# A change to a kernel

A Trainium2 kernel in raw Bass. Each change is traced through the code before it is run; then its result is given, and at the end why.

## The inputs

From the reference program:

~~~python
D_MODEL = 1024
BATCH = 1
SEQ = 1024
DEPTH = 1
DEC_BATCH = 8
DEC_SEQ = 4
PAST_LEN = 8192
PAGE_SIZE = 128
HEAD_DIM = 64
N_HEADS = 8
D_ATTN = N_HEADS * HEAD_DIM
D_CONV = D_MODEL - D_ATTN
CONV_WIDTH = 3
WINDOWS = (128, 512, 2048)
DILATIONS = (1, 4, 16)
MAX_WINDOW = max(WINDOWS)
Q_BLOCK = 128
D_IN = 3 * D_ATTN + 3 * D_CONV
D_FF = -(-8 * D_MODEL // (3 * 256)) * 256
RMS_EPS = 1e-6
ATTN_SCALE = HEAD_DIM ** -0.5
NEG_INF = -1e30
kernel_name = "hymba_longnet_shortconv_step"
_drawn_inputs = setup_inputs
def setup_inputs(seed: int = 0) -> dict:
    key = jax.random.key(seed)
    ks = jax.random.split(key, 16)
    f32 = jnp.float32
    n_buf = min(MAX_WINDOW, PAST_LEN)
    def nrm(k, shape, scale):
        return jax.random.normal(k, shape, f32) * scale
    return {
        'x_prompt': nrm(ks[0], (BATCH, SEQ, D_MODEL), 1.0),
        'x_sample': nrm(ks[1], (DEC_BATCH, DEC_SEQ, D_MODEL), 1.0),
        'state_attn_k': nrm(ks[2], (DEPTH, DEC_BATCH, n_buf, N_HEADS, HEAD_DIM), 1.0),
        'state_attn_v': nrm(ks[3], (DEPTH, DEC_BATCH, n_buf, N_HEADS, HEAD_DIM), 1.0),
        'state_conv': nrm(ks[4], (DEPTH, DEC_BATCH, CONV_WIDTH - 1, D_CONV), 1.0),
        'norm_mix_g': 1.0 + nrm(ks[5], (DEPTH, D_MODEL), 0.01),
        'w_in': nrm(ks[6], (DEPTH, D_MODEL, D_IN), D_MODEL ** -0.5),
        'w_conv': nrm(ks[7], (DEPTH, CONV_WIDTH, D_CONV), CONV_WIDTH ** -0.5),
        'w_out': nrm(ks[8], (DEPTH, D_ATTN + D_CONV, D_MODEL), (D_ATTN + D_CONV) ** -0.5),
        'norm_ffn_g': 1.0 + nrm(ks[9], (DEPTH, D_MODEL), 0.01),
        'w_gate': nrm(ks[10], (DEPTH, D_MODEL, D_FF), D_MODEL ** -0.5),
        'w_up': nrm(ks[11], (DEPTH, D_MODEL, D_FF), D_MODEL ** -0.5),
        'w_down': nrm(ks[12], (DEPTH, D_FF, D_MODEL), D_FF ** -0.5),
        'norm_final_g': 1.0 + nrm(ks[13], (D_MODEL,), 0.01),
    }
def setup_inputs(seed=0):
    import zlib
    import numpy as np
    out = dict(_drawn_inputs(seed))
    spreads = {}
    factors = {'norm_mix_g': 3.827,
     'norm_ffn_g': 39.864,
     'norm_final_g': 30.028,
     'state_attn_k': 2.942,
     'state_attn_v': 3.572}
    for name, (base, spread) in spreads.items():
        noise = np.random.default_rng([zlib.crc32(name.encode()), seed]).standard_normal(out[name].shape)
        drawn = base * np.exp(spread * noise) if base else spread * noise
        out[name] = __import__('jax').numpy.asarray(drawn.astype(out[name].dtype))
    for name, factor in factors.items():
        out[name] = (out[name] * factor).astype(out[name].dtype)
    return out
~~~

## The kernel

This version passes the check below. Parts that the changes do not touch are left out, as marked.

~~~python
from contextlib import ExitStack
import numpy as np
import concourse.bass as bass
from concourse import mybir
F32 = mybir.dt.float32
F32R = mybir.dt.float32r
I32 = mybir.dt.int32
I16 = mybir.dt.int16
ALU = mybir.AluOpType
ACT = mybir.ActivationFunctionType
AX = mybir.AxisListType
P = 128
D = 1024
KT = D // P
PROMPT = 1024
NB, NT = 8, 4
SAMP = NB * NT
TOK = PROMPT + SAMP
# ... lines 19 to 29 left out
HT = TOK // 2
QC = TOK // 4
SLOPE = [2.0 ** -(h + 1) for h in range(HEADS)]
FAR = 1536
KEYS = 4 * FAR // 16 + PAST - FAR
# ... lines 35 to 52 left out
def build(nc, xT, w, gains, taps, conv_state, state_k, state_v, yT, kT, v_out, conv_tail):
    with ExitStack() as ctx:
# ... lines 55 to 58 left out
        with nc.sbuf_tensor("qk_place", [P, KT * TOK], F32R) as qk_place:
# ... lines 60 to 62 left out
        ident = sb("ident", [P, P])
# ... lines 64 to 67 left out
        with nc.sbuf_tensor("late", [P, 2, KT, TOK], F32) as late:
            pass
        with nc.sbuf_tensor("combo", [P, 2, 4, 4 * HT], F32R) as combo:
# ... lines 71 to 73 left out
        with nc.sbuf_tensor("early", [P, 2, 4, TOK], F32) as early:
            pass
        with nc.sbuf_tensor("combo_b", [P, 2, 2, 4 * HT], F32R) as combo_b:
# ... lines 77 to 82 left out
        with ExitStack() as ffn:
            def over(name, shape, dt=F32):
                return ffn.enter_context(nc.sbuf_tensor(name, shape, dt))
            with nc.sbuf_tensor("third", [P, 8 * HT], F32) as third:
                pass
            combo_c = over("combo_c", [P, 2, 4 * HT], F32R)
            with nc.sbuf_tensor("norms", [P, 3, 4, HT], F32) as norms:
# ... lines 90 to 94 left out
        with nc.sbuf_tensor("v_buf", [P, 2, 2048], F32) as v_buf:
# ... lines 96 to 128 left out
        s3_f, y22 = (early[:, 1, 2 * x:2 * x + 2, :].rearrange("p k t -> p (k t)").rearrange("p (k t) -> p k t", k=4)
# ... lines 130 to 137 left out
        region = {"a": late[:, :, :, :].rearrange("p a k t -> p (a k t)"),
                  "b": early[:, :, :, :].rearrange("p a k t -> p (a k t)"),
# ... lines 140 to 143 left out
        def place(at, n=1):
            return region[at[0]][:, HT * at[1]:HT * (at[1] + n)]
# ... lines 146 to 153 left out
        wide = [place(at)[:, P * i:P * i + P] for at in (("c", 6), ("b", 15)) for i in range(3)]
        r_in, r_in2 = early[:, 0, 3, :], early[:, 1, 3, :]
# ... lines 156 to 161 left out
        v_low = early[0:SAMP, 0, 1, 0:512]
# ... lines 163 to 175 left out
        def parts(t, at):
            return t[:, at:at + 1024].rearrange("p (x n) -> p x n", x=2)
# ... lines 178 to 187 left out
        p_turn = [[v_buf[:, b, :].rearrange("p (k t) -> p k t", k=KT) for b in range(2)],
                  [late_p[:, 2048 * b:2048 * b + 2048].rearrange("p (k t) -> p k t", k=KT) for b in range(2)]]
        recip = [q_blk[:, t, 0:4, :].rearrange("p b x -> p (b x)") for t in range(4)]
        o_mixed = [s_turn[:, 4 + 2 * b:6 + 2 * b, :].rearrange("p a t -> p (a t)") for b in range(2)]
        def prow(t, h):
            i = t % KT
            n = P * (i + 1)
            if i == 0:
                return out32[:, :, :].rearrange("p a t -> p (a t)")[:, 1024 + P * h:1024 + P * h + P]
            if i == 1:
                return s_turn[:, 2 * h:2 * h + 2, :].rearrange("p a t -> p (a t)")
            base, room = ((3840, 768), (0, 896), (1792, 1024))[(i - 2) % 3]
            return resid[:, base + room * h:base + room * h + n]
        ps = ctx.enter_context(nc.psum_tensor("ps", [P, 8, 512], F32))
# ... lines 202 to 225 left out
        spread = sem("spread")
        conv_lo, q_zeroed = sem("conv_lo"), sem("q_zeroed")
# ... lines 228 to 232 left out
        scored, turned, pv_done = sem("scored"), sem("turned"), sem("pv_done")
# ... lines 234 to 236 left out
        exped, act_copied, mix_hi = sem("exped"), sem("act_copied"), sem("mix_hi")
# ... lines 238 to 249 left out
        dve_copied, mixed, mix_lo = sem("dve_copied"), sem("mixed"), sem("mix_lo")
# ... lines 251 to 259 left out
        def cols(c):
            return slice(CH * c, CH * (c + 1))
        def half(h):
            return slice(HT * h, HT * (h + 1))
        def quarter(c):
            return slice(QC * c, QC * (c + 1))
        def two_banks(b):
            return ps[:, b:b + 2, 0:QC]
        def slots(pos, n=1):
            return slice(512 * (pos % SLOTS), 512 * (pos % SLOTS) + 512 * n)
# ... lines 270 to 274 left out
        def split_ready(eng, key):
            if key in DVE_LOWS:
                eng.wait_ge(dve_split, DVE_LOWS.index(key) + 1)
# ... lines 278 to 293 left out
        def step_through(eng, s):
            i, k = divmod(s, HK)
# ... lines 296 to 303 left out
            else:
                eng.wait_ge(down_low, n - 2 * POOL_STEPS + 1)
        def down_weights(s):
            if s in EXTRA_NO:
                at = EXTRA[EXTRA_NO[s]][1]
                return [exact[at[0]][:, HT * (at[1] + x):HT * (at[1] + x) + 512] for x in range(2)]
            return w_hi_row[:, slots(DOWN_POS + RING_NO[s])], w_lo_row[:, slots(DOWN_POS + RING_NO[s])]
        def down_moving(s):
            if s in EXTRA_NO:
                at = EXTRA[EXTRA_NO[s]][0]
                return [exact[at[0]][:, HT * (at[1] + x):HT * (at[1] + x + 1)] for x in range(2)]
            return [t[:, HT * (RING_NO[s] % SLOTS):HT * (RING_NO[s] % SLOTS + 1)] for t in (hid_hi, hid_lo)]
        def down_words(s):
            return down_raw[AT[s] % DOWN_RAWS]
        def down_source(s):
            i, k = divmod(s, HK)
            return place(HOME[DOWN_FROM[DOWN_PRODUCTS[i]]][k])
        def piece_ready(eng, name, k):
            eng.wait_ge(part_in_a[name][k // 4], 16)
        def out_half(product, m):
# ... lines 324 to 335 stand in the diff
                if slot is not None or u >= STAGE:
                    sp.wait_ge(w_split, 2 * (u - STAGE) + 2)
                s = u % STAGE if slot is None else slot
                sp.dma_start(w_stage[:, s, :], w[u]).then_inc(w_in[s], 16)
            sp.dma_start(g_sb[:, :, :], gains).then_inc(x_in[0], 16)
            sp.dma_start(res[:, 0, :], xT[:, 0, :]).then_inc(x_in[0], 16)
            sp.dma_start(w_stage[:, 0, 0:256], w[0][:, 0:256]).then_inc(part_in, 16)
            sp.dma_start(res[:, 1, :], xT[:, 1, :]).then_inc(x_in[1], 16)
            sp.dma_start(w_stage[:, 0, 256:1024], w[0][:, 256:1024]).then_inc(w_in[0], 16)
            for k in range(2, KT):
                sp.dma_start(res[:, k, :], xT[:, k, :]).then_inc(x_in[k], 16)
            sp.dma_start(taps_sb[:, :, :], taps).then_inc(consts_in, 16)
            sp.dma_start(cst_sb[:, :, :, :], conv_state).then_inc(consts_in, 16)
            for u in range(1, 4):
                unit(u)
            def load_keys(m):
                b, hp = divmod(m, 4)
                if m >= 2:
                    sp.wait_ge(s_scored, m - 1)
                sp.dma_start(k_ring[m % 2][:, :, SAMP * (1 - b):SAMP * (1 - b) + KEYS],
                             state_k[hp, :, 4 * b:4 * b + 4, :]).then_inc(k_ld[m % 2], 16)
            def load_values(n):
                b, i = divmod(n, KBLK)
# ... lines 359 to 361 left out
            def store_parts(j):
                n, c = QK_ORDER[j]
                tk = slice(CH * c, min(CH * c + CH, PROMPT))
# ... lines 365 to 368 left out
            for u in range(QK_UNITS):
# ... lines 370 to 379 left out
                if u in FIRST_KEYS_BEHIND:
                    sp.wait_ge(raw_lo, KT)
                    sp.wait_ge(sq_done, KT)
                    load_keys(FIRST_KEYS_BEHIND.index(u))
            store_parts(QK_JOBS - 1)
            for i in range(V_JOBS):
                j, (tt, vb) = QK_JOBS + i, divmod(i, 2)
# ... lines 387 to 392 left out
                if vb and tt in SCORES_BEHIND:
                    load_keys(SCORES_BEHIND.index(tt) + 2)
# ... lines 395 to 421 left out
            def load_part(place_, unit_, second, arrived):
                at = 512 if second else 0
                sp.dma_start(f32(place_), qk_d[unit_, :, :, at:at + 512].rearrange("x p t -> p x t")).then_inc(arrived, 16)
            def load_queries(g):
                if g:
                    sp.wait_ge(scored, KT * (g - 1) + 4)
                load_part(st_q[0], g, False, q_first_in)
            def load_keys_first(g):
                if g >= 2:
                    sp.wait_ge(scored, KT * (g - 1))
                load_part(st_k[g % 2], 4 + g, False, k_first_in[g % 2])
            def load_second(g):
                if g:
                    sp.wait_ge(scored, KT * g if g > 1 else 5)
# ... lines 436 to 467 left out
            sp.wait_ge(turned, fills_through(STEPS))
# ... lines 469 to 475 left out
            def load_gate(i):
                if i < STAGE:
                    sp.wait_ge(w_split, 2 * (FFN0 - STAGE + i) + 2)
                elif i >= RAWS:
# ... lines 480 to 502 left out
            def load_down(n):
                s = STEP_ORDER[n]
                i, k = divmod(s, HK)
# ... lines 506 to 590 left out
        def _(pool):
            chain = Chain(pool, pool_chain)
            chain(pool.memset(ident[:, :], 0.0))
            pool.memset(ones[:, :], 1.0).then_inc(made, 1)
            chain(pool.affine_select(out=ident[:, :], in_=ident[:, :], compare_op=ALU.not_equal, fill=1.0,
                                     base=0, pattern=[[-1, P]], channel_multiplier=1))
            def split(u, slot, stage, arrived, released, hi=None, lo=None):
                pool.wait_ge(w_in[stage], arrived)
                if u == OUT0:
                    pool.wait_ge(scored, KT)
                if released is not None:
                    pool.wait_ge(job_done, released)
                    pool.tensor_tensor(gate_cell[:, 0:1], ones[:, 0:1], ones[:, 0:1], ALU.mult)
                hi, lo = (w_hi[:, slot, :], w_lo[:, slot, :]) if hi is None else (hi, lo)
# ... lines 605 to 641 left out
            def conv_low(p):
                pool.wait_ge(conv_hi, p + 1)
                pool.tensor_tensor(pair_lo[:, p, :], acc_c, f32(pair_hi[:, p, :]), ALU.subtract).then_inc(conv_lo, 1)
# ... lines 645 to 648 left out
            def spread_reciprocals(t):
# ... lines 650 to 652 left out
                if t >= 4:
                    pool.wait_ge(turned, rec_fill((t - 4) // 2) + 1)
                x = 2 * (t % 4)
                pool.tensor_copy(recip[t % 4].rearrange("p (h d) -> p h d", h=2),
                                 row_rec[:, x:x + 2].unsqueeze(2).broadcast_to([P, 2, HD])).then_inc(spread, 1)
            def mixed_low(u):
                g, q = u // 4, 256 * (u % 4)
                pool.wait_ge(mix_hi, u + 1)
                pool.tensor_tensor(act_lo[:, g, q:q + 256], o_mixed[u % 2], f32(act_hi[:, g, q:q + 256]),
# ... lines 662 to 664 left out
            for t in range(2, STEPS):
# ... lines 666 to 672 left out
            for u in range(STEPS // 2 - 3, STEPS // 2):
# ... lines 674 to 704 left out
            pool.wait_ge(pv_done, STEPS // 2)
# ... lines 706 to 749 left out
        def _(pe):
# ... lines 751 to 757 left out
            def tile_job(bank, c, slot):
                for k in range(KT):
                    mm = three_pass(ps[:, bank, 0:CH], slot, k, slice(P * k, P * k + P),
# ... lines 761 to 764 left out
            for k in range(KT):
# ... lines 766 to 768 left out
                for c in range(NC):
                    mm = three_pass(ps[:, IN_BANK + c, 0:CH], 0, k, slice(P * k, P * k + P),
# ... lines 771 to 797 left out
            def sample_scores(m):
                b, hp = divmod(m, 4)
# ... lines 800 to 809 left out
            def sample_turn(b):
                first, own = SAMP * (1 - b), KEYS * b
                pe.wait_ge(s_exped, b + 1)
                for i in range(KBLK):
                    mm = pe.transpose(ps[:, i // 4, P * (i % 4):P * (i % 4) + P],
                                      s_row[:, first + P * i:first + P * i + P], ident[:, :])
                pe.transpose(ps[0:SAMP, 1, 384:512], s_row[:, own:own + SAMP], ident[:, :]).then_inc(s_turned, 1)
# ... lines 817 to 824 left out
            def sample_values(n):
                b, i = divmod(n, KBLK)
# ... lines 827 to 837 left out
            def own_values():
                pe.wait_ge(own_copied, 2)
                for k in range(KT):
                    u, wc = k // 2, slice(512 * (k % 2), 512 * (k % 2) + 512)
# ... lines 842 to 844 left out
            for tt in range(VT - 1):
                tk = slice(P * tt, P * tt + P)
# ... lines 847 to 850 left out
                for k in range(KT):
# ... lines 852 to 854 left out
                    wc = slice(512 * (k % 2), 512 * (k % 2) + 512)
# ... lines 856 to 860 left out
                if tt in SCORES_BEHIND:
                    sample_scores(SCORES_BEHIND.index(tt))
            pe.wait_ge(val_copied, 2 * (VT - 7) + 2)
            own_values()
            def scores(t):
                g, i = divmod(t, KT)
                n = P * (i + 1)
                if i == 0:
                    pe.wait_ge(q_first_in, 16 * (g + 1))
                    pe.wait_ge(k_first_in[g % 2], 16 * (g // 2 + 1))
                if i == 4:
                    pe.wait_ge(second_in, 32 * (g + 1))
                if t == 0:
                    pe.wait_ge(s_copied, 6)
                    pe.wait_ge(s_kept, 2)
                if t:
                    pe.wait_ge(biased, 2 * banks_last_used(t) + 2)
                queries = st_q[0] if i < 4 else st_q[1] if g else q_begin
                for x, half in enumerate(sorted(score_halves(t))):
                    width = max(256, min(n - 512 * x, 512))
                    keys = (k_second if g else k_begin) if x else st_k[g % 2]
                    for y, z in ((0, 0), (0, 1), (1, 0)):
                        for h in range(2):
                            r = slice(HD * h, HD * h + HD)
# ... lines 885 to 909 stand in the diff
                half = (i + 1) // 2
                if u == 0 and part == 0:
                    pe.wait_ge(b_used, 12)
                if part == 0:
                    pe.wait_ge(v_in[g % 2], 16 * (g // 2 + 1))
                    pe.wait_ge(act_copied, copied_through(2 * u + 1, 0))
                    if copied_through(2 * u + 1, 1):
                        pe.wait_ge(dve_copied, copied_through(2 * u + 1, 1))
                    if u:
                        pe.wait_ge(mixed, u)
                for k in range(half * part, half * part + half):
                    qs = slice(P, 256) if k == i else slice(0, 256)
                    for h in range(2):
                        r = slice(HD * h, HD * h + HD)
                        mm = pe.matmul(ps[r, 7, qs], st_v[g % 2][:, k, r], p_turn[h][u % 2][:, k, qs],
                                       start=(k == 0), stop=(k == i))
                if part:
                    mm.then_inc(pv_done, 1)
            def out_job(j):
                n, c = OUT_ORDER[j]
                unit_ready(OUT0 + n)
                if j < 2:
                    pe.wait_ge(biased, 2 * STEPS)
                if j >= OUT_BANKS:
                    pe.wait_ge(h_done, j - OUT_BANKS + 1)
                if j == 2:
                    pe.wait_ge(act_copied, copied_through(STEPS, 0))
                    pe.wait_ge(dve_copied, copied_through(STEPS - 1, 1))
                slot = n if n < RING else n - 5
                w_n = late_units[n - 3] if n in (3, 4) else (w_hi[:, slot, :], w_lo[:, slot, :])
                out = ps[:, j % OUT_BANKS, 0:QC]
                for i, k in enumerate((4, 5, 6, 7, 0, 1, 2, 3)):
                    hi, lo = (act_hi, act_lo) if k < 4 else (pair_hi, pair_lo)
                    if k == 3 and n == 0:
                        pe.wait_ge(mix_lo, min(STEPS // 2 - 2 + c, STEPS // 2))
                    wk, tk = slice(P * k, P * k + P), quarter(c)
                    pe.matmul(out, w_n[0][:, wk], hi[:, k % 4, tk], start=(i == 0), stop=False)
                    pe.matmul(out, w_n[0][:, wk], lo[:, k % 4, tk], start=False, stop=False)
                    mm = pe.matmul(out, w_n[1][:, wk], hi[:, k % 4, tk], start=False, stop=(i == KT - 1))
                mm.then_inc(job_done, 1)
            def conv_bank_free(cj):
# ... lines 951 to 958 left out
                p, r = divmod(before, 9)
                pe.wait_ge((h_copied, c_used, b_used)[r // NC], NC * p + r % NC + 1)
            def last_conv_part(x):
                for k in (2 * x, 2 * x + 1):
                    mm = three_pass(ps[:, conv_bank(CONV_JOBS - 1), 0:CH], (CONV_UNITS - 1) % RING, k,
                                    slice(P * k, P * k + P), act_hi[:, k, cols(NC - 1)], act_lo[:, k, cols(NC - 1)],
# ... lines 965 to 967 left out
            for cj in range(CONV_JOBS - 1):
                n, c = divmod(cj, NC)
# ... lines 970 to 978 left out
                if cj in VALUES_BEHIND:
                    sample_values(VALUES_BEHIND.index(cj))
# ... lines 981 to 984 left out
                    sample_channels(0)
                if cj == 17:
                    sample_turn(1)
                if cj == 19:
                    sample_own_values(1)
                if cj in LATE_VALUES_BEHIND:
                    sample_values(KBLK + LATE_VALUES_BEHIND.index(cj))
                if cj == 31:
                    sample_channels(1)
                if cj == 33:
                    scores(0)
            conv_bank_free(CONV_JOBS - 1)
            last_conv_part(0)
            scores(1)
            last_conv_part(1)
            pe.wait_ge(h_copied, 12)
            pe.wait_ge(c_used, 12)
            for t in range(2, STEPS):
                if t == 3:
                    last_conv_part(2)
# ... lines 1005 to 1019 stand in the diff
            values(STEPS // 2 - 2, 0)
            out_job(0)
            turn(STEPS - 1)
            values(STEPS // 2 - 2, 1)
            turn(STEPS)
            out_job(1)
            values(STEPS // 2 - 1, 0)
            values(STEPS // 2 - 1, 1)
            def last_columns(q):
                pe.wait_ge(last_ss, (7, 11, 18)[q])
                if q == 1:
                    pe.wait_ge(down_put, TILES[6] + 1)
                for i, o in enumerate(HALF_TILES):
                    at = QC * (q % 2) + o
                    mm = pe.matmul(ps[:, COLUMN_BANK[q], i:i + 1], ssum_h[q // 2][:, at:at + P], ones[:, 0:1],
                                   start=True, stop=True)
                mm.then_inc(last_summed, 1)
            def keep_busy(times):
                pe.wait_ge(last_mean, 2)
                for _ in range(times):
                    pe.matmul(ps[:, 0, 0:P], ones[:, :], ones[:, :], start=True, stop=True)
            def final_columns():
                pe.wait_ge(last_ss, 21)
                for i, o in enumerate(HALF_TILES):
                    pe.matmul(ps[:, 1 + 2 * i, 0:1], ssum_h[1][:, QC + o:QC + o + P], ones[:, 0:1], start=True, stop=False)
                keep_busy(2)
                pe.wait_ge(last_sq, 24)
                for i, o in enumerate(HALF_TILES):
                    mm = pe.matmul(ps[:, 1 + 2 * i, 0:1], sq_part[3][:, o:o + P], ones[:, 0:1], start=False, stop=True)
                mm.then_inc(last_summed, 1)
                keep_busy(7)
            def last_rows(q):
# ... lines 1052 to 1054 left out
                for i, o in enumerate(HALF_TILES):
                    mm = pe.transpose(ps[:, ROW_BANK[q], o:o + P], wide[3 * (q % 2) + i], ident[:, :])
                mm.then_inc(last_spread, 1)
            def half_columns(h):
                pe.wait_ge(h_ss, HALF_END[h])
                for x in range(2):
                    for i, o in enumerate(HALF_TILES):
                        at = HT * h + QC * x + o
                        mm = pe.matmul(ps[:, 4, 3 * x + i:3 * x + i + 1], ssum_o[:, at:at + P], ones[:, 0:1],
                                       start=True, stop=True)
                mm.then_inc(half_cols, 1)
            def half_rows(h):
                pe.wait_ge(half_broad, 6 * h + 6)
                for x in range(2):
                    for i, o in enumerate(HALF_TILES):
                        mm = pe.transpose(ps[:, RSTD_BANK[h] + x, o:o + P], wide_h[:, 3 * x + i, :], ident[:, :])
                mm.then_inc(half_spread, 1)
            for j in range(2, OUT_JOBS):
                out_job(j)
# ... lines 1074 to 1077 left out
            def plain_job(product):
                bank = {"G1": 6, "U1": 2, "G2": 0, "U2": 2}[product]
# ... lines 1080 to 1082 left out
                elif product == "U1":
                    pe.wait_ge(h_done, OUT_JOBS)
                elif product == "G2":
# ... lines 1086 to 1088 left out
                first, second = (A11, A12) if product[1] == "1" else (A21, A22)
                at = half_slots(0, product[0])
                hi, lo = w_hi_row[:, at], w_lo_row[:, at]
                for x in range(2):
                    out, tk = ps[:, bank + x, 0:QC], slice(QC * x, QC * x + QC)
                    for k in range(KT):
# ... lines 1095 to 1100 left out
                        x_hi, x_lo = first if k < 4 else second
                        wk = slice(P * k, P * k + P)
# ... lines 1103 to 1106 left out
            def gate_job(f, product):
                bank = {"P2": 4, "P4": 0, "P7": 0}.get(product, 6 if f % 2 else 2)
                split_ready(pe, (f, product))
                if product == "P1":
                    if f == 1:
                        pe.wait_ge(silu1, 1)
                    elif f == 2:
# ... lines 1114 to 1116 left out
                elif product == "P2":
# ... lines 1118 to 1122 left out
                elif product == "P7":
# ... lines 1124 to 1127 left out
                elif product == "P6":
                    pe.wait_ge(p1_kept, f)
                elif product == "P5":
                    pe.wait_ge(u2_kept, f)
                elif product == "P3":
                    pe.wait_ge(up2, f)
                elif product == "P4":
                    pe.wait_ge(p7_kept, f)
                at = half_slots(f, product)
                hi, lo = w_hi_row[:, at], w_lo_row[:, at]
                x_hi, x_lo = MOVING[product]
                first = product in ("P1", "P2", "P7")
                for x in range(2):
                    out, tk = ps[:, bank + x, 0:QC], slice(QC * x, QC * x + QC)
                    for k in range(4):
                        if f == 1 and x == 0 and product in FIRST_LOWS:
                            pe.wait_ge(dve_lo, FIRST_LOWS[product] + k + 1)
                        wk = slice(P * k, P * k + P)
# ... lines 1146 to 1149 left out
            def bank_free(i, m):
                if i:
                    pe.wait_ge(down_put, TILES[i] - 4 + m + 1)
                elif m == 0:
                    pe.wait_ge(gate2, FT - 1)
                elif m == 1:
                    pe.wait_ge(hidden1, FT - 1)
                elif m == 2:
# ... lines 1158 to 1162 left out
            def down_tile(s, m, x):
                i, k = divmod(s, HK)
                fresh = DOWN_PRODUCTS[i] in CHAIN_STARTS
                (w_h, w_l), (x_h, x_l) = down_weights(s), down_moving(s)
                out, wk, tk = ps[:, 2 * m + x, 0:QC], slice(P * m, P * m + P), slice(QC * x, QC * x + QC)
# ... lines 1168 to 1230 left out
            for i, o in enumerate(HALF_TILES):
                mm = pe.transpose(ps[:, 4, o:o + P], wide[3 + i], ident[:, :])
            mm.then_inc(last_spread, 1)
        @block.scalar
        def _(act):
# ... lines 1236 to 1270 left out
            for j in range(QK_JOBS, QK_JOBS + V_JOBS):
# ... lines 1272 to 1280 left out
                tt, vb = divmod(i, 2)
# ... lines 1282 to 1293 left out
                act.wait_ge(s_turned, b + 1)
                if b:
                    act.wait_ge(s_pv, KBLK)
                copy(s_turn[:, 0:4, :], ps[:, 0, :].rearrange("p (i r) -> p i r", i=4)).then_inc(s_copied, 1)
                copy(s_turn[:, 4:7, :], ps[:, 1, 0:384].rearrange("p (i r) -> p i r", i=3)).then_inc(s_copied, 1)
                copy(s_turn[0:SAMP, 7, :], ps[0:SAMP, 1, 384:512]).then_inc(s_copied, 1)
            def conv_high(p):
                if p == 1:
                    for j in range(QK_JOBS - OUT_RING, QK_JOBS):
                        act.wait_ge(rows_stored[j % OUT_RING], 16 * rows_stored_by(j))
                act.wait_ge(b_used, NC * p + NC)
                copy(pair_hi[:, p, :], acc_c).then_inc(conv_hi, 1)
            sample_exp(0)
            sample_turned(0)
            conv_high(0)
            sample_exp(1)
            sample_turned(1)
            conv_high(1)
            conv_high(2)
            def exponential(t, h):
                x = 2 * (t % 4) + h
                act.wait_ge(biased, 2 * t + h + 1)
                act.activation(prow(t, h), prow(t, h), ACT.Exp, scale=-1.0, bias=row_neg[:, x:x + 1],
                               accum_out=row_sum[:, x:x + 1]).then_inc(exped, 1)
            def turned_copies(t, sums):
                for f in range(fills_through(t - 1), fills_through(t)):
                    if copies(f)[0] == 0 and (FILLS[f][1] == 2) == sums:
                        act.wait_ge(turned, f + 1)
                        if sums:
                            if t >= 6:
                                act.wait_ge(mix_lo, t // 2 - 2)
                        elif t >= 4:
                            act.wait_ge(pv_done, t // 2 - 1)
                        copy(*fill_tiles(f)).then_inc(act_copied, 1)
            def mixed_high(u):
                g, q = u // 4, 256 * (u % 4)
                act.wait_ge(mixed, u + 1)
                copy(act_hi[:, g, q:q + 256], o_mixed[u % 2]).then_inc(mix_hi, 1)
            for t in range(STEPS + 2):
                if t >= 2:
                    turned_copies(t - 2, False)
                if t < STEPS:
                    exponential(t, 0)
                if t < STEPS:
                    exponential(t, 1)
                if t >= 2:
                    turned_copies(t - 2, True)
                if t % 2 == 0 and t >= 6:
                    mixed_high((t - 6) // 2)
                if t == 4:
                    conv_high(3)
            mixed_high(STEPS // 2 - 2)
            turned_copies(STEPS, True)
            mixed_high(STEPS // 2 - 1)
            def square(j):
                n, c = OUT_ORDER[j]
                act.wait_ge(h_done, j + 1)
                if j >= 1:
                    act.wait_ge(h_ss, j)
                else:
                    act.wait_ge(act_copied, copied_through(STEPS, 0))
                    act.wait_ge(dve_copied, copied_through(STEPS - 1, 1))
                act.activation(ps[:, 5, 0:QC], res[:, n, quarter(c)], ACT.Square).then_inc(h_sq, 1)
            def bank_of(f):
                return 6 if f % 2 else 2
            def keep_p1(f):
                act.wait_ge(gate_done, GATE_NO[f, "P1"])
                if f >= 2:
                    act.wait_ge(h_out[0][f % 2], 16 * (f // 2))
                copy(b1[f % 2], two_banks(bank_of(f))).then_inc(p1_kept, 1)
            def keep_u2(f):
                act.wait_ge(gate_done, GATE_NO[f, "P6"])
                act.wait_ge(h_out[1][(f - 1) % 2], 16 * ((f - 1) // 2 + 1))
                copy(b2, two_banks(bank_of(f))).then_inc(u2_kept, 1)
            def keep_p7(f):
                act.wait_ge(gate_done, GATE_NO[f, "P7"])
# ... lines 1370 to 1387 left out
            def weight_high(f, product):
# ... lines 1389 to 1391 left out
                elif product in ("U", "P3"):
                    raw_ready(act, "up", f)
                else:
                    act.wait_ge(t_made, 4 * (f - 1) + ("P5", "P6", "P7", "P4").index(product) + 1)
                copy(w_hi_row[:, half_slots(f, product)], half_unit(f, product)).then_inc(half_hi, 1)
            def down_highs(s):
                i, k = divmod(s, HK)
# ... lines 1399 to 1408 left out
                elif RING_NO[s] < SLOTS:
# ... lines 1410 to 1517 left out
            def late_square(h, m):
# ... lines 1519 to 1525 left out
                elif h:
# ... lines 1527 to 1573 left out
        def _(dve):
# ... lines 1575 to 1599 left out
            def key_steps():
                token, turn = row_f[:, 1:2], row_f[:, 2:3]
                own = key_age.rearrange("p (n k) -> p n k", k=SAMP)[:, 0:30:29, :]
                ok = key_a.rearrange("p (n k) -> p n k", k=SAMP)[:, 0:30:29, :]
                yield chain(dve.tensor_scalar(key_age[:, SAMP:SAMP + KEYS], key_i[:, :], turn, None, ALU.add))
                yield chain(dve.tensor_scalar(own, own_i[:, :, :], token, None, ALU.add))
                yield chain(dve.tensor_scalar(ok, own, turn, None, ALU.is_le))
                yield chain(dve.scalar_tensor_tensor(own, own, 1.0, ok, ALU.add, ALU.mult))
                yield chain(dve.tensor_scalar(own, own, 1.0, None, ALU.subtract))
# ... lines 1609 to 1666 left out
            def put_own(m):
                b, hp = divmod(m, 4)
# ... lines 1669 to 1697 left out
            for j in range(QK_JOBS + V_JOBS):
# ... lines 1699 to 1710 left out
                if j < QK_JOBS and QK_ORDER[j][1] == NC - 1:
# ... lines 1712 to 1714 left out
                    if n < 4:
                        for hh in range(2):
                            r = slice(HD * hh, HD * hh + HD)
# ... lines 1718 to 1731 left out
                if j >= QK_JOBS and (j - QK_JOBS) % 2 and (j - QK_JOBS) // 2 in SCORES_BEHIND:
                    put_own(SCORES_BEHIND.index((j - QK_JOBS) // 2) + 2)
# ... lines 1734 to 1780 left out
            def conv_taps(p):
                if p:
                    dve.wait_ge(conv_lo, p)
# ... lines 1784 to 1800 left out
            def head_bias(g, h):
                chain(dve.scalar_tensor_tensor(bias_h[h][g % 2], age_i[:, :], -8.0 * SLOPE[2 * g + h], count8,
                                               ALU.mult, ALU.add))
            def biased_scores(t, h):
                i, x = t % KT, 2 * (t % 4) + h
                n = P * (i + 1)
                first = 512 * min(score_halves(t))
                dve.tensor_tensor_reduce(
                    prow(t, h), ps[:, 2 * h:2 * h + 2, :].rearrange("p a b -> p (a b)")[:, first:first + n],
                    bias_h[h][t // KT % 2][:, 896 - P * i:1024], -HD ** -0.5, 3e38, ALU.add, ALU.min,
                    row_neg[:, x:x + 1]).then_inc(biased, 1)
            def reciprocals(t):
                x = 2 * (t % 4)
                dve.wait_ge(exped, 2 * t + 2)
                dve.reciprocal(row_rec[:, x:x + 2], row_sum[:, x:x + 2]).then_inc(rec_done, 1)
            def turned_copies(t):
                for f in range(fills_through(t - 1), fills_through(t)):
                    if copies(f)[0] == 1:
                        dve.wait_ge(turned, f + 1)
                        if t >= 4:
                            dve.wait_ge(pv_done, t // 2 - 1)
                        dve.tensor_copy(*fill_tiles(f)).then_inc(dve_copied, 1)
            def mixed_out(u):
                dve.wait_ge(pv_done, u + 1)
                dve.wait_ge(act_copied, copies(rec_fill(u))[1])
                dve.tensor_tensor(o_mixed[u % 2], ps[:, 7, 0:256], o_mixed[u % 2], ALU.mult).then_inc(mixed, 1)
            def sample_mixed():
                dve.wait_ge(job_done, IN_JOBS)
                dve.wait_ge(s_kept, 2)
                dve.tensor_copy(act_hi[:, 0:4, PROMPT:TOK], o_s[:, :, :]).then_inc(s_mixed, 1)
                dve.wait_ge(s_mixed, 1)
                dve.tensor_tensor(act_lo[:, 0:4, PROMPT:TOK], o_s[:, :, :], f32(act_hi[:, 0:4, PROMPT:TOK]),
                                  ALU.subtract).then_inc(s_mixed, 1)
            def step(t):
                if t % 2 == 0 and t >= 6:
                    mixed_out((t - 6) // 2)
                if t == 4:
                    conv_out(3, 2)
                if t < STEPS:
                    dve.wait_ge(scored, t + 1)
                    if last_use(t) is not None:
                        dve.wait_ge(turned, fills_through(last_use(t)))
                    biased_scores(t, 0)
                    biased_scores(t, 1)
                if 1 <= t <= STEPS:
                    reciprocals(t - 1)
                if t >= 2:
                    turned_copies(t - 2)
                if t == 4:
                    sample_mixed()
                if t in BIAS_BEHIND:
                    if t == BIAS_BEHIND[0]:
                        dve.wait_ge(conv_lo, 4)
                    g, h = divmod(BIAS_BEHIND.index(t), 2)
                    head_bias(g + 1, h)
            sample_biased(0)
            conv_gated(0)
            conv_taps(0)
            put_own(6)
            put_own(7)
            conv_out(0, 0)
            conv_out(0, 1)
            conv_out(0, 2)
            conv_gated(1)
            sample_weighed(0)
            conv_taps(1)
            sample_biased(1)
            sample_kept(0)
            conv_out(1, 0)
            conv_out(1, 1)
            conv_out(1, 2)
            conv_gated(2)
            conv_taps(2)
            conv_out(2, 0)
            conv_out(2, 1)
            conv_out(2, 2)
            sample_weighed(1)
            dve.wait_ge(s_turned, 2)
            head_bias(0, 1)
# ... lines 1880 to 1882 left out
            head_bias(0, 0)
# ... lines 1884 to 1887 left out
            for t in range(2, STEPS + 2):
                step(t)
            mixed_out(STEPS // 2 - 2)
            mixed_out(STEPS // 2 - 1)
# ... lines 1892 to 1897 left out
            def add_squares(j):
# ... lines 1899 to 1902 left out
                else:
                    dve.wait_ge(h_ss, OUT_ORDER.index((n - 1, c)) + 1)
# ... lines 1905 to 1926 left out
            def first_low(f, product):
                dve.wait_ge(half_hi, HI_NO[f, product])
                at = half_slots(f, product)
                dve.tensor_tensor(w_lo_row[:, at], half_unit(f, product), f32(w_hi_row[:, at]), ALU.subtract
# ... lines 1931 to 1967 left out
            def fourth_sum(k):
                piece_ready(dve, "a12", k)
                low_ready(dve, DOWN_PRODUCTS.index("P5") * HK + k, 1)
# ... lines 1971 to 1990 left out
            def add_part_square(q, m):
# ... lines 1992 to 1994 left out
                at = ssum_h[h][:, QC * (q % 2):QC * (q % 2) + QC]
                dve.tensor_tensor(at, at, sq_part[m], ALU.add).then_inc(last_ss, 1)
            def last_means(q):
                dve.wait_ge(last_summed, q + 1)
                sums = ps[:, 1:6:2, 0] if q == 3 else ps[:, COLUMN_BANK[q], 0:3]
                dve.tensor_scalar(r_last[:, q, :], sums, 1.0 / D, EPS, ALU.mult, ALU.add).then_inc(last_mean, 1)
# ... lines 2001 to 2107 left out
            for n in range(POOL_STEPS + HK, DOWN_STEPS):
                step = STEP_ORDER[n]
                i, k = divmod(step, HK)
# ... lines 2111 to 2160 left out
class Chain:
# ... lines 2162 to 2170 left out
    def end(self, start):
# ... lines 2172 to 2185 left out
STEPS = 4 * KT
# ... lines 2187 to 2202 left out
def lay_out():
# ... lines 2204 to 2206 left out
    for what in ORDER:
        if what[0] == 0:
            if what[1][1] == "1":
                POS[0, what[1][0]] = at = FIRST_POS[0, what[1][0]]
                splits.append((0, what[1][0]))
                GATE_AT[at] = GATE_AT[at + 1] = GATE_NO[0, what[1][0] + "2"]
                pos += 2
        else:
            POS[what] = FIRST_POS.get(what, pos)
            GATE_AT[POS[what]] = GATE_NO[what]
            splits.append(what)
# ... lines 2218 to 2237 left out
EXTRA = [(("a", 8), ("a", 10)), (("a", 12), ("a", 14)), (("a", 16), ("a", 0)), (("a", 2), ("b", 11)), (("b", 13), ("a", 18))]
# ... lines 2239 to 2242 left out
EXTRA_NO = {HK * i + SLOTS + e: e for i in (4, 6) for e in range(len(EXTRA))}
RING_STEPS = [x for x in range(DOWN_STEPS) if x not in EXTRA_NO]
RING_NO = {x: r for r, x in enumerate(RING_STEPS)}
def step_order():
    out = []
    for i, product in enumerate(DOWN_PRODUCTS):
        for k in range(HK if product not in SPLIT else SLOTS):
            out.append(HK * i + k)
            if product in SPLIT and k < HK - SLOTS:
                out.append(HK * i + SLOTS + k)
# ... lines 2253 to 2259 left out
COLUMN_BANK, ROW_BANK = [0, 0, 2], [2, 4, 6, 2]
# ... lines 2261 to 2269 left out
Y11_AT, Y12_AT, Y21_AT, Y22_AT, S1_AT, S2_AT, S3_AT, S4_AT = ([MADE.index((n, k)) + 1 for k in range(4)] for n in (
    "y11", "y12", "y21", "y22", "s1", "s2", "s3", "s4"))
FIRST_LOWS = {"P7": 16, "P6": 20, "P5": 24, "P3": 28}
BIAS_BEHIND = [6, 7, 11, 12, 19, 20]
OUT_BANKS = 4
def jobs_through(u):
    if u < QK_UNITS:
        return QK_ORDER.index((u, NC - 1)) + 1
    if u < CONV0:
        return QK_JOBS + V_JOBS
    if u < OUT0:
        return QK_JOBS + V_JOBS + NC * (u - CONV0 + 1)
    return IN_JOBS + OUT_ORDER.index((u - OUT0, 3)) + 1
def conv_bank(cj):
    return {CONV_JOBS - 2: 3, CONV_JOBS - 1: 7}.get(cj, 3 + cj % CONV_RING)
def conv_before(cj):
    return max(b for b in range(-CONV_RING, cj) if conv_bank(b) == conv_bank(cj))
def kept_through(j):
    return sum((2 if n < 4 else 1) for n, c in QK_ORDER[:j + 1] if c == NC - 1)
def rows_stored_by(j):
    return sum(1 if i >= QK_JOBS else 3 if QK_ORDER[i][0] >= 4 else 2 for i in range(j % OUT_RING, j + 1, OUT_RING))
ROWS_STORED = [rows_stored_by(j) for j in sorted(range(QK_JOBS + V_JOBS - OUT_RING, QK_JOBS + V_JOBS), key=lambda j: j % OUT_RING)]
def fills():
# ... lines 2293 to 2301 stand in the diff
def rec_fill(u):
    return FILLS.index((2 * u + 2, 2, 0, 2))
FILLS = fills()
def fills_through(t):
    return sum(1 for f in FILLS if f[0] <= t)
def copies(f):
    by = 1 if FILLS[f][2] else 0
    return by, sum(1 for g in FILLS[:f + 1] if (1 if g[2] else 0) == by)
def copied_through(t, by):
    return sum(1 for f in FILLS if f[0] <= t and (1 if f[2] else 0) == by)
def score_halves(t):
    i = t % KT
    return {0, 1} if i >= 4 else {i % 2 if t >= 4 else 0}
def banks_last_used(t):
    return max(s for s in range(t) if score_halves(s) & score_halves(t))
def last_use(t):
    i = t % KT
    back = t - KT if i < 2 else t - 3 if i >= 5 else t - {2: 5, 3: 5, 4: 5}[i]
    return back if back >= 0 else None
def weight_units(w_in, w_out, w_gate, w_up, w_down):
    def tile(w, c):
        return w[:, c:c + P].reshape(KT, P, P).transpose(1, 0, 2).reshape(P, 1024)
    def wide(w, c, quarter):
# ... lines 2325 to 2369 left out
~~~

## The check

Each version is built for the chip and then run in the instruction-level simulator with its race detector on. The run must end, and the outputs must be finite and agree with the reference within bounds. A version can fail by a data race, a semaphore race, a deadlock, NaN or inf, wrong values, a read of memory that it has not written, or a refusal by the build. The simulator fills memory that was never written with NaN and refuses most reads of bytes that still belong to an earlier tile.

## Change 1, to the kernel above

~~~diff
--- before.py
+++ after.py
@@ -324,12 +324,17 @@
             n, h = {"P1": (m, 0), "P2": (m, 0), "P6": (m, 1), "P4": (m, 1), "P5": (m + 4, 1), "P7": (m + 4, 1),
                     "P3": (m + 4, 0)}[product]
             return res[:, n, half(h)].rearrange("p (x t) -> p x t", x=2)
+        def fill_place(f):
+            by, n = copies(f)
+            return (6, 256) if by else (4, 256 * ((n - 1) % 2))
         def fill_tiles(f):
             t, h, k0, nk = FILLS[f]
+            bank, at = fill_place(f)
+            turned_ = ps[:, bank:bank + 2, at:at + 64 * nk].rearrange("p y (k q) -> p y k q", k=nk)
             if h == 2:
-                return o_mixed[(t // 2 - 1) % 2], ps[:, 4 + f % 3, 0:256]
-            return (p_turn[h][t // 2 % 2][:, k0:k0 + nk, P * (t % 2):P * (t % 2) + P],
-                    ps[:, 4 + f % 3, 0:P * nk].rearrange("p (k t) -> p k t", k=nk))
+                return o_mixed[(t // 2 - 1) % 2].rearrange("p (k y q) -> p y k q", k=2, y=2), turned_
+            own = p_turn[h][t // 2 % 2][:, k0:k0 + nk, P * (t % 2):P * (t % 2) + P]
+            return own.rearrange("p k (y q) -> p y k q", y=2), turned_
         @block.sync
         def _(sp):
             def unit(u, slot=None):
@@ -885,25 +890,24 @@
                             mm = pe.matmul(ps[:, 2 * h + half, 0:width], queries[r, y, P * (i % 4):P * (i % 4) + P],
                                            keys[r, z, 0:width], start=(y == z), stop=(y == 1))
                 mm.then_inc(scored, 1)
-            def turn(t, second=(False, True), heads=(0, 1, 2)):
-                for f in range(fills_through(t - 1), fills_through(t)):
+            def turn(t, begin=0, end=5):
+                for f in range(fills_through(t - 1), fills_through(t))[begin:end]:
                     h, k0, nk = FILLS[f][1:]
-                    if (k0 > 0) not in second or h not in heads:
-                        continue
-                    if f >= 3:
-                        copied, n = copies(f - 3)
-                        pe.wait_ge((act_copied, dve_copied)[copied], n)
+                    bank, at = fill_place(f)
+                    by, n = copies(f)
+                    if by and n > 1:
+                        pe.wait_ge(dve_copied, n - 1)
+                    elif not by and n > 2:
+                        pe.wait_ge(act_copied, n - 2)
                     if h == 2:
-                        u = t // 2 - 1
-                        pe.wait_ge(spread, 2 * u + 2)
-                        for x in range(2):
-                            mm = pe.transpose(ps[:, 4 + f % 3, P * x:P * x + P], recip[(2 * u + x) % 4], ident[:, :])
-                        mm.then_inc(turned, 1)
-                        continue
-                    pe.wait_ge(exped, 2 * t + h + 1)
+                        pe.wait_ge(spread, t)
+                    else:
+                        pe.wait_ge(exped, 2 * t + h + 1)
                     for k in range(nk):
-                        mm = pe.transpose(ps[:, 4 + f % 3, P * k:P * k + P],
-                                          prow(t, h)[:, P * (k0 + k):P * (k0 + k) + P], ident[:, :])
+                        block_ = recip[(t - 2 + k) % 4] if h == 2 else prow(t, h)[:, P * (k0 + k):P * (k0 + k) + P]
+                        for y in range(2):
+                            q = slice(64 * y, 64 * y + 64)
+                            mm = pe.transpose(ps[:, bank + y, at + 64 * k:at + 64 * k + 64], block_[q, :], ident[q, q])
                     mm.then_inc(turned, 1)
             def values(u, part):
                 g, i = u // 4, 2 * (u % 4) + 1
@@ -1005,15 +1009,12 @@
                     pe.wait_ge(b_used, 11)
                 if t == 4:
                     last_conv_part(3)
-                early_turn = t % KT == 6
-                if early_turn:
-                    turn(t - 2, second=(False,), heads=(0,))
+                early = 1 if t % KT == 6 else 0
+                turn(t - 2, 0, early)
                 scores(t)
-                turn(t - 2, second=(False,), heads=(1,) if early_turn else (0, 1))
-                turn(t - 2, second=(True,))
+                turn(t - 2, early)
                 if t >= 4:
                     values((t - 4) // 2, t % 2)
-                turn(t - 2, heads=(2,))
             pe.wait_ge(conv_lo, 4)
             pe.wait_ge(s_mixed, 2)
             turn(STEPS - 2)
@@ -2293,9 +2294,11 @@
     out = []
     for t in range(STEPS):
         i = t % KT
+        if i >= 4:
+            out += [(t, 0, 4, i - 3)]
         out += [(t, h, 0, min(i + 1, 4)) for h in range(2)]
         if i >= 4:
-            out += [(t, h, 4, i - 3) for h in range(2)]
+            out += [(t, 1, 4, i - 3)]
         if t >= 2 and t % 2 == 0:
             out.append((t, 2, 0, 2))
     return out + [(STEPS, 2, 0, 2)]
~~~

### Trace

1. The diff, hunk by hunk.
   - `fill_place(f)` is new. A fill copied by DVE (`by` = 1) lies in banks 6 and 7 at column 256. A fill copied by ACT (`by` = 0) lies in banks 4 and 5, at column 0 or 256 by the parity of its count.
   - `fill_tiles` now reads two banks through a `p y k q` view. The destinations are `p_turn` and `o_mixed`, viewed the same way.
   - `turn` takes a range `begin:end`. It waits on `dve_copied` n-1 or `act_copied` n-2, and does each transpose as two halves of 64 rows, one per bank.
   - The step loop issues `turn(t - 2, 0, early)`, then `scores(t)`, then `turn(t - 2, early)`, then `values`. The reciprocal fill moves ahead of `values`.
   - `fills()` puts `(t, 0, 4, i - 3)` first for i >= 4.

2. Shapes. `block_[q, :]` is [64, 128], `ident[q, q]` is a 64x64 identity starting at partition 0 or 64, and the output is [128, 64]. For nk = 4 a fill has 64*4 = 256 columns per bank, so 256+256 = 512 stays inside a bank. `own` as "p k (y q) -> p y k q" has shape [128, 2, nk, 64], equal to `turned_`. `o_mixed` of 256 columns splits as k=2, y=2, q=64. Query 64y+q of block k comes from bank y, column 64k+q, so the layout is right. All PSUM users here are PE, ACT and DVE, which are allowed.

3. Can the two row tiles collide with each other? y = 0 uses rows 0-63 and writes `bank`; y = 1 uses rows 64-127 and writes `bank + 1`. The Trainium skill's PSUM page forbids different row tiles in one bank at once. Adjacent halves take different banks, and this suspicion closes on `ps[:, bank + y, ...]`.

4. Order of fills and copies. For t = 4, FILLS gives (4,0,4,1), (4,0,0,4), (4,1,0,4), (4,1,4,1), (4,2,0,2). At PE step t = 6, `early` is 1 and only the first goes ahead of `scores(6)`; the rest follow. ACT copies the two k0 = 0 fills, then the sum fill after its exponentials, the same order as `copies` counts. DVE copies the first and the fourth in `turned_copies(4)`, after its `biased_scores(6, ...)`. The fourth waits for `dve_copied` n-1; that copy's own waits are the first fill's `turned` and an older `pv_done`. `spread` to t equals the old 2u+2 with u = t//2-1. No cycle appears: the sum fill needs reciprocals of steps t-2 and t-1, and DVE has those by step t, after `scores(t)`.

5. Reuse of the bytes. ACT fill n takes half (n-1)%2 and waits for `act_copied` n-2, so the bytes of the same half are free. DVE fills have one place and wait for n-1. By bytes, the fills are ordered.

6. Is it ordered by bank? At t = 2, `turn(0)` issues fill 1 (h = 0) into banks 4 and 5 at column 0, and fill 2 (h = 1) into the same banks at column 256. `elif not by and n > 2` gives n = 2 no copy wait. It waits only for `exped` 2. ACT at its step 2 does `copy(*fill_tiles(0))` after `turned` 1, reading banks 4 and 5 on all partitions. PE writes banks 4 and 5 for fill 2 as soon as fill 1 is done, and nothing orders the two. A middle trip, n = 10, waits for 8, so the copy of 9 is again free to run beside it. Before the change, consecutive fills rotated `4 + f % 3` and lay in different banks. The PSUM page says that a TensorE write against a ScalarE read of one bank and quadrant collides even at disjoint columns. This is a finding: bank conflicts arise from the first pair of fills.

7. Bank 7 against `values`, which accumulates in `ps[r, 7, qs]`, columns 0 to 255. At t = 7 `turn(5, 0)` does (5,0,4,2) and (5,1,4,2) into banks 6 and 7; then `values(1, 1)` begins with no wait, because `part` is 1. DVE's copy of (5,1,4,2) reads bank 7 while PE adds into bank 7. That is a second conflict.

8. `mixed_out(1)` on DVE reads `ps[:, 7, 0:256]` after `pv_done` 2. At PE step 8, `turn(6)` begins with (6,0,4,3) into bank 7, after `dve_copied` n-1 and `exped`. PE waits for `mixed` only in `values`, later. The read and the transpose share bank 7 with nothing between them.

9. What of the accumulation bits? `values(1, 0)` at t = 6 covers k = 0 and 1 with `start=(k == 0)`; `values(1, 1)` at t = 7 covers k = 2 and 3 without start. Between them the transposes of `turn(5)` write bank 7. If a transpose begins its own group, its flag clears bank 7's bits in all four quadrants. On a chip the k = 2 matmul would then overwrite the partial sum, losing keys 0 to 255 of that unit, and the outputs would be finite and wrong. The flag of `pe.transpose` is not printed, so this step is likely rather than shown. For u = 0, `turn(3)` has no k0 = 4 fill, so that unit escapes.

10. Other bank users. `last_conv_part` accumulates in bank 7 until t = 4, and the first fill in bank 7 is at t = 6, after `values(0, 0)` waited for `b_used` 12. `square` writes bank 5 only after `copied_through(STEPS, 0)`. Both close on those waits.

11. Weighing. The conflict of step 6 comes first, at the second fill, and recurs with almost every pair; steps 7 and 8 add more in bank 7. On a chip the bit clearing of step 9 would show only in the outputs. The forecast is a race report for unordered accesses to one PSUM bank, with wrong values next should only overlapping bytes be counted.

Verdict before the run: it fails with a data race (chance of passing: 8 in 100).

### Result

The version failed with a data race.

~~~text
PsumBankConflict: PSUM bank conflict (core 0): Activation READ(ps) and the earlier PE WRITE(ps) both use PSUM bank 4, partitions 0-31, and nothing orders them: the earlier instruction is PE instruction #1821 and engine Activation is only synchronized with PE instructions through #1820.
Prior Instruction I-3822 :  PE Matmult wait:S[exped]>=2 out=[dt.float32@ps_set+2304:[[4096, 128], [1, 64]]] in=[dt.float32@ident_set:[[128, 64], [1, 64]], dt.float32@out32_set+1152:[[1408, 64], [1, 128]]] start_tensor_calc=True stop_tensor_calc=True is_transpose=True tile_size=(64, 128) tile_position=(0, 0) 
Current Instruction I-12417 : ACT Activation wait:S[turned]>=1 out=[dt.float32@v_buf_set:[[4096, 128], [1, 128]]] in=[dt.float32@ps_set+2048:[[4096, 128], [512, 2], [1, 64]], 0, 1, 0] func=ActivationFunctionType.Copy  update:S[act_copied]++1
~~~

## Trying a fix

Step 6 found this: PE instruction #1821 (I-3822, `exped` 2, `ps` offset 2304, bank 4 column 256) is fill 2; Activation I-12417 copies fill 1 from 2048, synchronized through #1820. Steps 7 to 9 bar bank 7, so every fill needs banks 4 and 5 and the preceding copy.

~~~diff
--- before.py
+++ after.py
@@ -325,11 +325,7 @@
                     "P3": (m + 4, 0)}[product]
             return res[:, n, half(h)].rearrange("p (x t) -> p x t", x=2)
-        def fill_place(f):
-            by, n = copies(f)
-            return (6, 256) if by else (4, 256 * ((n - 1) % 2))
         def fill_tiles(f):
             t, h, k0, nk = FILLS[f]
-            bank, at = fill_place(f)
-            turned_ = ps[:, bank:bank + 2, at:at + 64 * nk].rearrange("p y (k q) -> p y k q", k=nk)
+            turned_ = ps[:, 4:6, 0:64 * nk].rearrange("p y (k q) -> p y k q", k=nk)
             if h == 2:
                 return o_mixed[(t // 2 - 1) % 2].rearrange("p (k y q) -> p y k q", k=2, y=2), turned_
@@ -894,10 +890,7 @@
                 for f in range(fills_through(t - 1), fills_through(t))[begin:end]:
                     h, k0, nk = FILLS[f][1:]
-                    bank, at = fill_place(f)
-                    by, n = copies(f)
-                    if by and n > 1:
-                        pe.wait_ge(dve_copied, n - 1)
-                    elif not by and n > 2:
-                        pe.wait_ge(act_copied, n - 2)
+                    if f:
+                        copied, n = copies(f - 1)
+                        pe.wait_ge((act_copied, dve_copied)[copied], n)
                     if h == 2:
                         pe.wait_ge(spread, t)
@@ -908,5 +901,5 @@
                         for y in range(2):
                             q = slice(64 * y, 64 * y + 64)
-                            mm = pe.transpose(ps[:, bank + y, at + 64 * k:at + 64 * k + 64], block_[q, :], ident[q, q])
+                            mm = pe.transpose(ps[:, 4 + y, 64 * k:64 * k + 64], block_[q, :], ident[q, q])
                     mm.then_inc(turned, 1)
             def values(u, part):
~~~

Each fill now waits for the copy of `f - 1` on whichever engine makes it, so no copy shares banks 4 and 5 with a transpose. Bank 7 keeps only the sums of `values`. The new risk is a deadlock from the tighter waits; each printed copy needs only scores already issued, also after the loop. Left-out Pool lines and a second fault in the halved transposes remain as smaller doubts. Chance of passing: 85 in 100.

The patched version passed the check.

The pass bears out that waiting for the copy of `f - 1` removes the conflict, without deadlock; the patched version was not run on a chip. It cures the fault and gives up the column double buffering and the overlap of copies with later fills. "every fill needs banks 4 and 5" is too strong: bank 6 was free too. Nor do copies need "only scores": `act.wait_ge(pv_done, t // 2 - 1)` and `act.wait_ge(mix_lo, t // 2 - 2)` also hold some. Leaving bank 7 was not tested alone.

## Why change 1 failed

The deciding rule, conflict by bank and quadrant whatever the columns, is in the message and on the Trainium skill's PSUM page. Before the change, `4 + f % 3` and the wait from `copies(f - 3)` kept it.

That page measures TensorE writes overlapping ScalarE reads on trn2: a collision error and wrong data read. A chip would be harmed when the two overlap. This kernel on a chip: not run.

The trace in hindsight. Step 6 decided it and named the pair that the message prints.

Step 9 rested on an unprinted flag. The message now shows `start_tensor_calc=True` on such a transpose, so by the PSUM page the clearing of bank 7's bits between `values(1, 0)` and `values(1, 1)` would follow; wrong values from it on a chip are likely, not run.

Steps 7 and 8, also not run, stand on the printed waits. The patched version has none of these three faults: its fills use banks 4 and 5, and from the first fill to the last `mixed_out` bank 7 is left to `values` and its reader `mixed_out`, apart from the conv job that ends before `values` begins. The try's "Bank 7 keeps only the sums of `values`" leaves out that job and later users such as the `"G1"` job of `plain_job`, which takes banks 6 and 7.

To carry over. When PSUM tiles are repacked so that one bank holds two buffers in different columns, check each engine's wait by bank and quadrant, not by bytes: a second buffer in the bank and quadrants being read gives no double buffering. If an accumulation group stays open in such a bank, check also which start flags land in its quadrants between its matmuls.
